# A change to a kernel

A Trainium2 kernel in raw Bass. Each change is traced through the code before it is run; then its result is given, and at the end why.

## The inputs

From the reference program:

~~~python
D_MODEL = 1024
BATCH = 1
SEQ = 256
DEPTH = 2
RMS_EPS = 1e-6
CONV_WIDTH = 4
N_BRANCH = 3
LRU_WIDTH = 1024
LRU_BLOCKS = 16
LRU_BLOCK_DIM = LRU_WIDTH // LRU_BLOCKS
LRU_C = 8.0
GDN_HEADS = 8
GDN_DK = 128
GDN_DV = 128
GDN_QK_WIDTH = GDN_HEADS * GDN_DK
GDN_V_WIDTH = GDN_HEADS * GDN_DV
GDN_CHUNK = 64
RWKV_HEADS = 16
RWKV_HD = 64
RWKV_WIDTH = RWKV_HEADS * RWKV_HD
RWKV_DECAY_RANK = 64
RWKV_ICLR_RANK = 64
RWKV_GATE_RANK = 128
RWKV_GN_EPS = 64e-5
RWKV_SIZES = (RWKV_WIDTH, RWKV_WIDTH, RWKV_WIDTH, RWKV_DECAY_RANK, RWKV_ICLR_RANK, RWKV_GATE_RANK)
RWKV_IN_WIDTH = sum(RWKV_SIZES)
RWKV_OFFSETS = tuple(sum(RWKV_SIZES[:i + 1]) for i in range(len(RWKV_SIZES) - 1))
IN_SIZES = (LRU_WIDTH, LRU_WIDTH, 2 * GDN_QK_WIDTH + GDN_V_WIDTH, GDN_V_WIDTH, GDN_HEADS, GDN_HEADS, RWKV_IN_WIDTH, N_BRANCH * D_MODEL)
IN_WIDTH = sum(IN_SIZES)
IN_OFFSETS = tuple(sum(IN_SIZES[:i + 1]) for i in range(len(IN_SIZES) - 1))
PEER_HEADS = 8
PEER_NKEYS = 128
~~~

The reference program's inputs, by name, type and shape:

~~~text
x: float32 [1, 256, 1024]
norm_mix_w: float32 [2, 1024]
norm_ffn_w: float32 [2, 1024]
final_norm_w: float32 [1024]
w_in: float32 [2, 1024, 12560]
lru_conv_w: float32 [2, 4, 1024]
lru_conv_b: float32 [2, 1024]
lru_w_a: float32 [2, 16, 64, 64]
lru_b_a: float32 [2, 1024]
lru_w_x: float32 [2, 16, 64, 64]
lru_b_x: float32 [2, 1024]
lru_lambda: float32 [2, 1024]
gdn_conv_w: float32 [2, 4, 3072]
gdn_a_log: float32 [2, 8]
gdn_dt_bias: float32 [2, 8]
gdn_norm_w: float32 [2, 128]
rwkv_mu: float32 [2, 3328]
rwkv_w0: float32 [2, 1024]
rwkv_w_up: float32 [2, 64, 1024]
rwkv_a0: float32 [2, 1024]
rwkv_a_up: float32 [2, 64, 1024]
rwkv_g_up: float32 [2, 128, 1024]
rwkv_k_k: float32 [2, 1024]
rwkv_k_a: float32 [2, 1024]
rwkv_r_k: float32 [2, 16, 64]
rwkv_lnx_w: float32 [2, 1024]
rwkv_lnx_b: float32 [2, 1024]
merge_b: float32 [2, 3072]
p_lru: float32 [2, 1024, 1024]
p_gdn: float32 [2, 1024, 1024]
p_rwkv: float32 [2, 1024, 1024]
w_out: float32 [2, 1024, 1024]
peer_wq: float32 [2, 1024, 2048]
peer_keys: float32 [2, 8, 2, 128, 128]
peer_u: float32 [2, 16384, 1024]
peer_v: float32 [2, 16384, 1024]
~~~

## The kernel

This version passes the check below. Parts that the changes do not touch are left out, as marked.

~~~python
import math
from collections import namedtuple
from contextlib import ExitStack
import concourse.bass as bass
from concourse import mybir
F32 = mybir.dt.float32
U32 = mybir.dt.uint32
F32R = mybir.dt.float32r
ALU = mybir.AluOpType
ACT = mybir.ActivationFunctionType
AX = mybir.AxisListType
P = 128
T = 256
D = 1024
KT = D // P
NB = T // P
# ... lines 17 to 38 left out
        self.sem, self.book, self.name, self.looped, self.n = sem, book, name, looped, 0
# ... lines 40 to 45 left out
    def one(self, label=None):
        self.n += 1
        if label:
            self.book[self.name, label] = self.n
        return 1
# ... lines 51 to 55 left out
    def at(self, label, i=0):
        return (i + 1) * self.per() + self.index(label) if self.looped else self.index(label)
    def before(self, label, i):
        return i * self.per() + self.index(label)
    def now(self, i=0):
        assert self.n > 0
        return (i + 1) * self.per() + self.n if self.looped else self.n
# ... lines 63 to 66 left out
def _program(nc, ctx, A, out, book):
# ... lines 68 to 84 left out
        at = sum(n for other, n in CONST_COLS[:[x for x, _ in CONST_COLS].index(name)])
        v = made_of_shapes[:, at:at + dict(CONST_COLS)[name]]
        return v.rearrange("p (x c) -> p x c", c=P) if kw.get("rows") else v
    ident = const("ident")
    ones = const("ones")
    blk64 = const("blk64")
    upto = const("upto")
    after = const("after")
# ... lines 93 to 105 left out
    banks = [ctx.enter_context(nc.psum_tensor(f"bank{i}", [P, 512], F32)) for i in range(8)]
# ... lines 107 to 129 left out
    ya, yb, yc = base(KT, T), base(KT, T), base(KT, T)
# ... lines 131 to 133 left out
    class MixNorm:
# ... lines 135 to 176 left out
        def scalar(self, a, w, between=lambda n: None):
            V, S, hw, rs = self.V, self.S, self.hw, self.rs
            def weighted(ks):
                for k in ks:
                    a.activation(hw[:, k], h[:, k], ACT.Copy, scale=w[:, k:k + 1]).then_inc(S.sem, S.one(f"hw{k}"))
# ... lines 182 to 184 left out
            a.activation(rs, rs, ACT.Sqrt).then_inc(S.sem, S.one("root"))
            weighted(range(self.FIRST, KT))
            between(1)
        def vector(self, v, between=lambda: None):
            V, E, S, rs = self.V, self.E, self.S, self.rs
            self.square(v, 3).then_inc(V.sem, V.one("sq3"))
            v.wait_ge(E.sem, E.at("ss"))
            v.tensor_scalar(rs, self.ss, 1.0 / D, EPS, ALU.mult, ALU.add).then_inc(V.sem, V.one("ms"))
            between()
            v.wait_ge(S.sem, S.at("root"))
            v.reciprocal(rs, rs).then_inc(V.sem, V.one("rs"))
# ... lines 196 to 222 left out
    def turn(te, ps, n):
        for _ in range(n):
            te.matmul(ps[:, 0:P], ident, ident, start=True, stop=True)
    def project(te, ps, slot, x=None, ks=range(KT)):
        x = xn if x is None else x
        for k in ks:
            mm = te.matmul(ps, ring[:, slot, k * P:(k + 1) * P], x[:, k, :], start=(k == 0), stop=(k == KT - 1))
        return mm
    class Split:
# ... lines 232 to 240 left out
        def rest(self, v, raw, n, parity, halves=(0, 1)):
            for half in halves:
                v.wait_ge(self.high, 2 * n + half + 1)
                v.tensor_tensor(f32r(w_parts[:, 1, parity, self.cols(half)]), raw[:, self.cols(half)],
                                w_parts[:, 0, parity, self.cols(half)], ALU.subtract).then_inc(self.low, 1)
        def free(self, sp, n):
            sp.wait_ge(self.low, 2 * n + 2)
        def project(self, te, ps, n, parity, part, x_parts=x_parts):
            for k in range(2 * part, 2 * part + 2):
                self.project_k(te, ps, n, parity, k, x_parts)
        def project_k(self, te, ps, n, parity, k, x_parts=x_parts):
# ... lines 252 to 261 left out
            engine.wait_ge(self.used, self.PRIME + 2 * n + 2)
        def skip(self, engine, sem, n, tiles, prime=0):
            engine.wait_ge(sem, prime + 2 * n)
            engine.sem_inc(sem, 2 * tiles)
    def softplus_exp(a, S, x, e, tag):
# ... lines 267 to 273 stand in the diff
        v.wait_ge(V.sem, V.now())
        v.tensor_tensor(z, z, e, ALU.mult).then_inc(V.sem, V.one())
        v.wait_ge(V.sem, V.now())
# ... lines 277 to 290 stand in the diff
            self.pload = lru_params
            self.par, self.wax = gdn_made.lru_par, gdn_made.lru_gates
            self.small = gdn_made.lru_small
            r = Region(LRU_GATES_AT)
            self.rr, self.ii = r(KT, T), r(KT, T)
# ... lines 296 to 298 left out
            self.c = {n: k for k, n in enumerate(LRU_COLS)}
# ... lines 300 to 314 left out
                k, x = divmod(m, 2)
                bias = self.c[("ba", "bx")[x]]
                a.wait_ge(self.E.sem, self.E.at(self.name(m)))
                a.activation((self.rr, self.ii)[x][:, k, :], banks[self.BANKS[m]][:, 0:T], ACT.Sigmoid, bias=self.par[:, k, bias:bias + 1])\
                    .then_inc(self.S.sem, self.S.one(self.name(m)))
# ... lines 320 to 331 stand in the diff
            for k in ks:
                v.wait_ge(S.sem, S.at(f"r{k}"))
                v.tensor_scalar(rr[:, k, :], rr[:, k, :], spl[:, k:k + 1], LRU_C, ALU.mult, ALU.mult).then_inc(V.sem, V.one(f"nla{k}"))
        def scalar(self, a, tile, decays, rates):
            V, S, rr, aa, bb = self.V, self.S, self.rr, self.aa, self.bb
            a.wait_ge(V.sem, V.at(f"nla{KT - 1}"))
            a.activation(bb, rr, ACT.Tanh).then_inc(S.sem, S.one("tanh"))
            a.activation(aa, rr, ACT.Exp, scale=-1.0).then_inc(S.sem, S.one("a"))
# ... lines 340 to 342 left out
            a.activation(rr, rr, ACT.Exp, scale=-2.0).then_inc(S.sem, S.one("a2"))
# ... lines 344 to 347 left out
            a.activation(ya, ya, ACT.Gelu_apprx_tanh).then_inc(S.sem, S.one("gelu"))
# ... lines 349 to 352 left out
        def vector(self, v, tile, decays):
# ... lines 354 to 363 left out
            for n in range(2):
                ks = slice(n * KT // 2, (n + 1) * KT // 2)
                v.tensor_tensor(bb[:, ks], bb[:, ks], ii[:, ks], ALU.mult).then_inc(V.sem, V.one("bx"))
# ... lines 367 to 375 left out
            v.tensor_tensor(ya, ya, rr, ALU.mult).then_inc(V.sem, V.one("ya"))
# ... lines 377 to 381 left out
    def invert64_pe(te, E, S, V, G, i, NLM, T_, TT, X, bX, bY, bYT, fill, whole=False, apart=False, inside=None):
# ... lines 383 to 416 left out
    def invert64_vec(v, E, V, i, T_, TT, bY, bYT, fill, whole=None):
# ... lines 418 to 445 left out
    lru = Lru()
# ... lines 447 to 475 left out
    def rwkv_phase(l):
# ... lines 477 to 479 left out
        V, S, E, G = steps("rwB_vec", True), steps("rwB_act", True), steps("rwB_pe", True), steps("rwB_pool", True)
        VF, SF, EF = steps("rwF_vec", True), steps("rwF_act", True), steps("rwF_pe", True)
# ... lines 482 to 499 left out
        small = r_(2 * P)
        lmu, lom = r_(2), r_(2)
        Z = r_(3, T)
        assert r_.at_ == LRU_GATES_AT
        WA, SG = r_(T), r_(T)
        (kkr, sq, sg, cs, cm, Pm, Pp, Pi, rs, aa, kk, kf, kp, nb) = (r_(T) for _ in range(14))
# ... lines 506 to 523 left out
        b2, b3, b4, b5, b6, b7 = banks[2:8]
# ... lines 525 to 537 left out
        def sync(sp):
# ... lines 539 to 541 left out
            sp.dma_start(small, A["rwkv_up"][l, 0]).then_inc(loaded[3], 16)
# ... lines 543 to 561 left out
            def other_tiles(i, ahead):
                sp.wait_ge(E.sem, E.before("gate", i))
                sp.dma_start(small, A["rwkv_up"][l, i]).then_inc(loaded[3], 16)
# ... lines 565 to 591 left out
        def pe_piece(te, i, j, first=False):
# ... lines 593 to 601 left out
        def pe_gates(te, i):
            te.wait_ge(loaded[3], 16 * i + 16)
            te.matmul(b5[:, 0:T], small[0:64, 0:P], WA[0:64, :], start=True, stop=True).then_inc(EA.sem, EA.one("w"))
            te.matmul(b6[:, 0:T], small[64:128, 0:P], WA[64:128, :], start=True, stop=True).then_inc(EA.sem, EA.one("a"))
        def pe_sums(te, i):
            te.wait_ge(SA.sem, SA.at(step_of("a", i), i))
            te.wait_ge(VA.sem, VA.at(step_of("sq", i), i))
            te.matmul(b6[:, 0:T], blk64, sq, start=True, stop=True).then_inc(EA.sem, EA.one("ss"))
        def act_gates(a, i):
            a.wait_ge(VA.sem, VA.before("KR", i))
            a.wait_ge(EA.sem, EA.at("a", i))
            a.activation(sg, b5[:, 0:T], ACT.Sigmoid, bias=col(i, "w0")).then_inc(SA.sem, SA.one("sg"))
            a.activation(aa, b6[:, 0:T], ACT.Sigmoid, bias=col(i, "a0")).then_inc(SA.sem, SA.one("a"))
        def act_decays(a, i):
            a.wait_ge(VA.sem, VA.at(step_of("cm", i), i))
            a.activation(Pp, cs, ACT.Exp, scale=-DECAY).then_inc(SA.sem, SA.one("Pp"))
            a.activation(Pm, cm, ACT.Exp, scale=-DECAY).then_inc(SA.sem, SA.one("Pm"))
            a.activation(Pi, cs, ACT.Exp, scale=DECAY).then_inc(SA.sem, SA.one("Pi"))
        def act_roots(a, i):
            a.wait_ge(VA.sem, VA.at(step_of("rs0", i), i))
            a.activation(rs, rs, ACT.Sqrt).then_inc(SA.sem, SA.one("rs"))
        def vec_decays(v, i):
# ... lines 624 to 626 left out
            v.tensor_tensor(cm, cs, sg, ALU.subtract).then_inc(VA.sem, VA.one("cm"))
# ... lines 628 to 630 left out
        def vec_squares(v, i):
            v.wait_ge(VA.sem, VA.at("shift1", i))
            v.tensor_scalar(kkr, Z[:, 1], col(i, "k_k"), None, ALU.mult).then_inc(VA.sem, VA.one())
            v.tensor_tensor(kp, Z[:, 1], kf, ALU.mult).then_inc(VA.sem, VA.one("kp"))
            v.wait_ge(VA.sem, VA.now(i))
            v.tensor_tensor(sq, kkr, kkr, ALU.mult).then_inc(VA.sem, VA.one("sq"))
        def vec_sums(v, i):
            v.wait_ge(EA.sem, EA.at("ss", i))
            v.tensor_scalar(rs, b6[:, 0:T], EPS, None, ALU.add).then_inc(VA.sem, VA.one("rs0"))
        def vec_bonus(v, i):
            v.scalar_tensor_tensor(rk, Z[:, 0], col(i, "r_k"), kp, ALU.mult, ALU.mult).then_inc(VA.sem, VA.one("rk"))
        def vec_roots(v, i, half):
            at = slice(half * P, half * P + P)
            v.wait_ge(SA.sem, SA.at(step_of("rs", i), i))
            v.reciprocal(rs[:, at], rs[:, at]).then_inc(VA.sem, VA.one())
        def vec_key(v, i):
            v.wait_ge(VA.sem, VA.now(i))
            v.tensor_tensor(kk, kkr, rs, ALU.mult).then_inc(VA.sem, VA.one())
# ... lines 649 to 658 left out
        def vec_queries(v, i):
            two = lambda x: x.rearrange("p (b c) -> p b c", b=NB)
            v.tensor_tensor(KR[:, :, 1], two(Z[:, 0]), two(Pp), ALU.mult).then_inc(VA.sem, VA.one())
# ... lines 662 to 666 left out
        def pe_side(te, i, what, ks, more):
            ps = f_bank[int(what[1])]
            for k in ks:
                if k == 0:
                    if what == "f1":
                        te.wait_ge(SF.sem, SF.before("f3", i))
                    elif what == "f0":
                        te.wait_ge(*((VA.sem, VA.at("shift1", i + 1)) if more else lru.gate_done(9)))
                    elif what == "f2":
                        te.wait_ge(*((VA.sem, VA.at("shift2", i + 1)) if more else lru.gate_done(12)))
                    else:
                        te.wait_ge(SF.sem, SF.at({"f3": "f0", "f4": "f2"}[what], i))
                n = SIDES.index(what)
                if n < 2:
                    if k % (KT // 2) == 0:
                        te.wait_ge(side_rest, 4 * i + 2 * n + k // (KT // 2) + 1)
                    w_hi, w_lo = f32r(side_high[:, n, k * P:(k + 1) * P]), f32r(side_low[:, n, k * P:(k + 1) * P])
                    x_hi, x_lo = (f32r(x_parts[:, x, k]) for x in range(2))
                    te.matmul(ps, w_hi, x_hi, start=(k == 0), stop=False)
                    te.matmul(ps, w_hi, x_lo, start=False, stop=False)
                    mm = te.matmul(ps, w_lo, x_hi, start=False, stop=(k == KT - 1))
                    if k == KT - 1:
                        mm.then_inc(EF.sem, EF.one(what))
                else:
                    W.project_k(te, ps, tile(what, i), parity(what, i), k)
# ... lines 692 to 712 left out
        def pool_side_rest(g, i, n):
            for half in range(2):
                g.wait_ge(side_rounded, 4 * i + 2 * n + half + 1)
                g.tensor_tensor(f32r(side_low[:, n, W.cols(half)]), ring[:, F_SLOT + n, W.cols(half)],
                                side_high[:, n, W.cols(half)], ALU.subtract).then_inc(side_rest, 1)
        def act_side(a, i, n):
# ... lines 719 to 722 left out
            if n == 0:
                a.activation(ya[:, i], f_bank[n], ACT.Copy).then_inc(SF.sem, SF.one("f0"))
            elif n == 1:
                a.activation(yb[:, i], f_bank[n], ACT.Identity, bias=lru_par[:, i, lc["cb"]:lc["cb"] + 1],
                             scale=lru_par[:, i, lc["w3"]:lc["w3"] + 1]).then_inc(SF.sem, SF.one("f1"))
# ... lines 728 to 737 left out
        def act_piece(a, i, s):
            if s == 2:
                a.wait_ge(V.sem, V.before("bv", i))
                a.wait_ge(E.sem, E.before("vT", i))
# ... lines 742 to 744 left out
            a.activation(Z[:, s, :], ps_of(s, i), ACT.Copy, scale=col(i, "om_" + "rkv"[s])).then_inc(SA.sem, SA.one(f"z{s}"))
# ... lines 746 to 749 left out
        def pe_body(te, i, more):
            def fill(lev, y):
                if more:
                    pe_piece(te, i + 1, 2 * lev + y)
                elif lev and y == 0:
                    if lev == 1:
                        te.wait_ge(SF.sem, SF.before("f4", i))
                        te.wait_ge(VF.sem, VF.at("tap3", i))
                        te.wait_ge(lru.pload, 32)
# ... lines 759 to 774 left out
            mm.then_inc(E.sem, E.one("vT"))
            te.matmul(b6[:, T:2 * T], small[:, P:2 * P], SG, start=True, stop=True).then_inc(E.sem, E.one("gate"))
# ... lines 777 to 810 left out
            def first_fill(lev, y):
                if (lev, y) == (1, 0):
                    te.matmul(b7[:, 0:T], blk64, rk, start=True, stop=True).then_inc(E.sem, E.one("bonus"))
# ... lines 814 to 835 left out
            for q in range(T // CH):
                b, hf = divmod(q, 2)
                if q:
# ... lines 839 to 843 left out
                    if q == 1 and not more:
                        te.wait_ge(*lru.gate_done(10))
                    te.matmul(b5[:, 0:P], KR[:, b, 0], St, start=True, stop=True).then_inc(E.sem, E.one(f"R{q}"))
# ... lines 847 to 917 left out
        def act_body(a, i, more):
# ... lines 919 to 951 left out
            a.activation(BK, b5[:, :].rearrange("p (m c) -> p m c", m=4), ACT.Copy).then_inc(S.sem, S.one("BK"))
            a.wait_ge(E.sem, E.at("vT", i))
# ... lines 954 to 958 left out
            a.activation(gt, b6[:, T:2 * T], ACT.Copy).then_inc(S.sem, S.one("gate"))
# ... lines 960 to 963 left out
            a.activation(T_, b5[:, 0:4 * CH].rearrange("p (m c) -> p m c", m=4), ACT.Copy).then_inc(S.sem, S.one("invT"))
            a.wait_ge(E.sem, E.at("AV", i))
            a.activation(AVO, b6[:, :].rearrange("p (m c) -> p m c", m=4), ACT.Copy).then_inc(S.sem, S.one("AVO"))
            invert64_act(a, E, S, i, X, b2, fill)
            for q in range(T // CH):
                a.wait_ge(E.sem, E.at(f"U{q}", i))
                rows = halves[q % 2]
                a.activation(UX[rows, q % 2], b7[rows, 0:P], ACT.Copy).then_inc(S.sem, S.one(f"U{q}"))
# ... lines 972 to 993 left out
        def scalar(a):
            norm.scalar(a, norm_w[:, 2 * l], lambda n: act_round(a, 0, "k", halves=(n,)))
            a.activation(norm.root, ones[:, 0:1], ACT.Tanh).then_inc(S0.sem, S0.one("table"))
            def high(half):
                ks = slice(half * KT // 2, (half + 1) * KT // 2)
                norm.half_ready(a, half)
                a.activation(f32r(x_parts[:, 0, ks]), xn[:, ks], ACT.Copy).then_inc(x_high, 1)
            def lora(s):
                a.wait_ge(V0.sem, V0.at(f"z{s}"))
                a.activation((WA, SG)[s], (rk, kf)[s], ACT.Copy, scale=lom[:, s:s + 1]).then_inc(S0.sem, S0.one(f"l{s}"))
# ... lines 1004 to 1030 left out
        def vec_body(v, i, more):
            def fill(n):
                if more and n == 2:
                    vec_decays(v, i + 1)
                if n == 2:
                    if more:
                        vec_piece(v, i + 1, 0)
# ... lines 1038 to 1043 stand in the diff
                    vec_piece(v, i + 1, 1)
# ... lines 1045 to 1050 stand in the diff
                    vec_rest(v, i, "f0", (1,))
            if more:
                VA.begin()
            VF.begin()
            V.begin()
            for x, (dst, bk) in enumerate(((G1, (b2, b4)), (G2, (b3, b7)))):
                v.wait_ge(E.sem, E.at(f"g{x}", i))
                for hh in range(2):
                    v.tensor_tensor(dst[:, 2 * hh:2 * hh + 2].rearrange("p b x c -> p b (x c)"),
                                    bk[hh][:, 0:NB * P].rearrange("p (b c) -> p b c", b=NB),
                                    rmask64.rearrange("p x c -> p (x c)").unsqueeze(1).to_broadcast([P, NB, P]),
                                    ALU.mult).then_inc(V.sem, V.one(f"m{x}{hh}"))
                if x == 0:
                    v.wait_ge(V.sem, V.now(i))
                    v.tensor_tensor(TT, G1[:, :, 0], lmask64[:, 0].unsqueeze(1).to_broadcast([P, 4, CH]), ALU.mult)\
                        .then_inc(V.sem, V.one())
                    v.wait_ge(V.sem, V.now(i))
                    v.tensor_tensor(TT, TT, ident64.unsqueeze(1).to_broadcast([P, 4, CH]), ALU.add)\
# ... lines 1069 to 1073 left out
            v.tensor_tensor(bv, b7[:, 0:T], Z[:, 2], ALU.mult).then_inc(V.sem, V.one("bv"))
            if more:
                vec_rest(v, i + 1, "k")
            v.wait_ge(S.sem, S.at("invT", i))
            invert64_vec(v, E, V, i, T_, TT, b3, b4, fill)
            def out_add(q):
                b, hf = divmod(q, 2)
                rows = halves[hf]
# ... lines 1082 to 1089 stand in the diff
                if q:
                    v.wait_ge(E.sem, E.at(f"R{q}", i))
                    v.tensor_tensor(Rs[rows], b5[rows, 0:P], AVO[rows, b], ALU.add).then_inc(V.sem, V.one(f"R{q}"))
                    if not more:
                        lru.vector_logs(v, range(3 * q - 3, min(3 * q, KT)))
# ... lines 1095 to 1107 left out
            bc = lambda x: x.unsqueeze(2).to_broadcast([P, 4, HD])
# ... lines 1109 to 1124 left out
            v.reciprocal(va4, va4).then_inc(V.sem, V.one())
# ... lines 1126 to 1132 left out
            v.tensor_scalar(y, b4[:, 0:T], col(i, "ln_w"), col(i, "ln_b"), ALU.mult, ALU.add).then_inc(V.sem, V.one("y0"))
# ... lines 1134 to 1136 left out
            v.tensor_tensor(yc[:, i], y, gt, ALU.mult).then_inc(V.sem, V.one("y2"))
# ... lines 1138 to 1144 left out
        def vector(v):
            norm.vector(v, lambda: vec_rest(v, 0, "k", (0,)))
            def whole(s):
                v.wait_ge(E0.sem, E0.at(f"lora{s}"))
                v.tensor_tensor((rk, kf)[s], banks[2 + s][:, 0:T], norm.rs, ALU.mult).then_inc(V0.sem, V0.one(f"z{s}"))
# ... lines 1150 to 1154 left out
            def low(half):
                ks = slice(half * KT // 2, (half + 1) * KT // 2)
                norm.half_ready(v, half)
                v.wait_ge(x_high, half + 1)
                v.tensor_tensor(f32r(x_parts[:, 1, ks]), xn[:, ks], x_parts[:, 0, ks], ALU.subtract).then_inc(x_low, 1)
# ... lines 1160 to 1176 left out
            v.tensor_scalar(kkr, Z[:, 1], col(0, "k_k"), None, ALU.mult).then_inc(VA.sem, VA.one())
# ... lines 1178 to 1186 left out
            v.tensor_tensor(kp, Z[:, 1], kf, ALU.mult).then_inc(VA.sem, VA.one())
# ... lines 1188 to 1227 left out
    def gdn_phase(l, rwkv):
# ... lines 1229 to 1231 left out
        V, S, E, G = steps("gdB_vec", True), steps("gdB_act", True), steps("gdB_pe", True), steps("gdB_pool", True)
        VG, EG = steps("gdG_vec", True), steps("gdG_pe", True)
# ... lines 1234 to 1241 left out
        st = r_(4, 4)
        GZ = r_(2, T)
        rs = r_(8)
# ... lines 1245 to 1247 left out
        GB = r_(2, 4, P)
        RB = r_(8, P)
        KQ = r_(4, 2, P)
        KN, DT = r_(4, P), r_(4, P)
        assert r_.at_ == lru.gates_end
        Z = r_(8, T)
        assert r_.at_ == LRU_DECAYS_AT
        DTs, DTi, eg, nkbe, qe = (r_(4, P) for _ in range(5))
        NLT, QKT, Kt, Vt = r_(4, P), r_(4, P), r_(4, P), r_(4, P)
# ... lines 1257 to 1265 left out
        b2, b3, b4, b5, b6, b7 = banks[2:8]
        four = lambda b: b[:, :].rearrange("p (m c) -> p m c", m=4)
        qs = Z[:, 0:2].rearrange("p h (b c) -> p (h b) c", b=NB)
        ks = Z[:, 2:4].rearrange("p h (b c) -> p (h b) c", b=NB)
        bc4 = lambda x: x.unsqueeze(1).to_broadcast([P, 4, P])
        def sync(sp):
# ... lines 1272 to 1274 left out
            for i in range(1, NI):
# ... lines 1276 to 1281 left out
                if i > 1:
                    sp.wait_ge(EG.sem, EG.before("g3", i - 1))
                    tile_g(sp, l, i - 1, 3)
                for n in range(3):
                    sp.wait_ge(EG.sem, EG.before(f"g{n}", i))
# ... lines 1287 to 1290 left out
            sp.wait_ge(EG.sem, EG.before("g3", NI - 1))
# ... lines 1292 to 1295 left out
            for n in range(4):
                sp.wait_ge(EG.sem, EG.at(f"g{n}", NI - 1))
# ... lines 1298 to 1301 left out
        ps_g = [banks[n % 2][:, 0:T] for n in range(4)]
        def pe_piece(te, i, s, parts=range(4), first=False):
            for part in parts:
# ... lines 1305 to 1313 left out
                if first:
                    mm = project(te, ps_of(s, i), s % 4, ks=range(2 * part, 2 * part + 2))
                    if part == 3:
                        mm.then_inc(EA.sem, EA.one(f"z{s}"))
                else:
                    W.project(te, ps_a[s], 8 * i + s, s % 2, part)
        def act_round(a, i, s):
            a.wait_ge(loaded[s % 4], 32 * i + 16 * (s // 4) + 16)
# ... lines 1322 to 1328 stand in the diff
            elif n == 1:
                te.wait_ge(VG.sem, VG.before("g3", i))
            elif n == 2:
                te.wait_ge(VG.sem, VG.at("g0", i))
            elif more:
# ... lines 1334 to 1340 stand in the diff
            v.tensor_tensor(z, z, ps_g[n], ALU.mult).then_inc(VG.sem, VG.one(f"g{n}"))
        def act_piece(a, i, s, first=False):
            if s == 0:
                a.wait_ge(V.sem, V.before("kb", i))
                a.wait_ge(E.sem, E.before("vT", i))
# ... lines 1346 to 1349 left out
            if s < 6:
                w3 = par[:, 2 * i + s % 2, 4 * (s // 2) + 3:4 * (s // 2) + 4]
                a.activation(Z[:, s, :], ps_of(s, i), ACT.Copy, scale=w3).then_inc(SA.sem, SA.one(f"z{s}"))
            else:
                a.activation(Z[:, s, :], ps_of(s, i), ACT.Copy).then_inc(SA.sem, SA.one(f"z{s}"))
        def vec_piece(v, i, s):
# ... lines 1356 to 1358 left out
            for sh in (1, 2, 3):
# ... lines 1360 to 1362 left out
                v.scalar_tensor_tensor(Z[:, s, sh:T], ps_of(s, i)[:, 0:T - sh], par[:, 2 * i + s % 2, tap:tap + 1],
                                       Z[:, s, sh:T], ALU.mult, ALU.add).then_inc(VA.sem, VA.one(f"tap{sh}_{s}"))
        def pe_body(te, i, more):
            def fill(n, y):
# ... lines 1367 to 1369 left out
                    pe_piece(te, i + 1, n, (range(3), range(3, 4))[y])
                elif n and (y == 0 or n > 5):
                    if (n, y) == (1, 0):
                        te.wait_ge(VG.sem, VG.at("g1", i))
                    turn(te, ps_g[1], 2)
# ... lines 1375 to 1400 stand in the diff
            mm.then_inc(E.sem, E.one("kT"))
            te.wait_ge(V.sem, V.at("kb", i))
            for q in range(4):
                bk = (b2, b3)[q // 2]
                mm = te.matmul(bk[:, (q % 2) * T:(q % 2 + 1) * T], KN[:, q], KQ[:, q], start=True, stop=True)
                if q % 2:
                    mm.then_inc(E.sem, E.one(f"g{q // 2}"))
            pe_side(te, i, 2, more)
            te.wait_ge(S.sem, S.at("eg", i))
            te.wait_ge(V.sem, V.at("TT0", i))
            te.sem_inc(passed, 1)
            for q in range(4):
                for rows in halves:
                    mm = te.matmul(b4[rows, q * CH:(q + 1) * CH], TT[rows, q], ident64[rows], start=True, stop=True)
# ... lines 1415 to 1421 left out
            invert64_pe(te, E, S, V, G, i, NLM, T_, TT, X, b5, b2, b3, level_fill, whole=True, apart=True)
            te.wait_ge(V.sem, V.at("inv5T", i))
            te.sem_inc(passed, 1)
            for q in range(4):
                mm = te.matmul(b5[64:128, q * CH:(q + 1) * CH], NLT[0:64, q, 64:128], T_[0:64, q], start=True, stop=True)
# ... lines 1427 to 1436 left out
            te.wait_ge(S.sem, S.at("Vt", i))
            two = lambda b: b[:, 0:2 * P].rearrange("p (h c) -> p h c", h=2)
            for hh in range(2):
                mm = te.matmul(two(b6)[:, hh], TW[:, 2 * hh], Vt[:, 2 * hh], start=True, stop=True)
# ... lines 1441 to 1443 left out
            for hh in range(2):
                mm = te.matmul(two(b4)[:, hh], Kt[:, 2 * hh], Us[:, hh], start=True, stop=True)
            mm.then_inc(E.sem, E.one("S"))
            for hh in range(2):
                mm = te.matmul(two(b7)[:, hh], QKT[:, 2 * hh], Us[:, hh], start=True, stop=True)
            mm.then_inc(E.sem, E.one("O0"))
            te.wait_ge(S.sem, S.at("S", i))
            for hh in range(2):
                mm = te.matmul(two(b5)[:, hh], nkbe[:, 2 * hh + 1], St[:, hh], start=True, stop=True)
            mm.then_inc(E.sem, E.one("R"))
            fill(7, 1)
            te.wait_ge(V.sem, V.at("R", i))
            for hh in range(2):
                mm = te.matmul(two(b6)[:, hh], TW[:, 2 * hh + 1], Rs[:, hh], start=True, stop=True)
# ... lines 1458 to 1464 left out
            pe_side(te, i, 3, more)
            te.wait_ge(V.sem, V.at("on", i))
            for hh in range(2):
                for b in range(NB):
                    mm = te.transpose(four(b3)[:, 2 * hh + b], O[:, b, hh], ident)
            mm.then_inc(E.sem, E.one("yT"))
            if not more:
                turn(te, b4, 5)
            E.end()
            EG.end()
        def tensor(te):
            te.wait_ge(pload, 64)
            E.prime(te)
            EG.prime(te)
# ... lines 1479 to 1486 left out
            te.wait_ge(*lru.gate_done(2 * KT - 1))
            for s in range(8):
                if s == 3:
                    te.wait_ge(V0.sem, V0.at("g"))
                    te.matmul(b3[:, 0:16], upto, GA[:, 0], start=True, stop=True)
# ... lines 1492 to 1494 left out
            te.wait_ge(lru.V.sem, lru.V.at("ya"))
# ... lines 1496 to 1499 left out
        def act_body(a, i, more):
# ... lines 1501 to 1503 left out
                if more:
                    act_piece(a, i + 1, n)
            if more:
                SA.begin()
# ... lines 1508 to 1526 stand in the diff
            a.wait_ge(E.sem, E.at("T0", i))
            a.activation(T_, b4[:, 0:4 * CH].rearrange("p (m c) -> p m c", m=4), ACT.Copy).then_inc(S.sem, S.one("invT"))
            fill(0)
            invert64_act(a, E, S, i, X, b5, fill)
            a.wait_ge(E.sem, E.at("inv6X", i))
            a.activation(X[64:128], b5[64:128, 0:4 * CH].rearrange("p (m c) -> p m c", m=4), ACT.Copy).then_inc(S.sem, S.one("inv6X"))
# ... lines 1533 to 1535 left out
            a.activation(Us, two(b6), ACT.Copy).then_inc(S.sem, S.one("U0"))
            a.wait_ge(E.sem, E.at("S", i))
            a.activation(St, two(b4), ACT.Copy).then_inc(S.sem, S.one("S"))
            a.wait_ge(E.sem, E.at("O0", i))
            a.activation(O[:, 0], two(b7), ACT.Copy).then_inc(S.sem, S.one("O0"))
            a.wait_ge(E.sem, E.at("U1", i))
            a.activation(Us, two(b6), ACT.Copy).then_inc(S.sem, S.one("U1"))
# ... lines 1543 to 1550 left out
        def scalar(a):
            def decays():
                a.activation(ea, rows[:, 0], ACT.Exp).then_inc(S0.sem, S0.one("ea"))
# ... lines 1554 to 1557 left out
            def rates():
# ... lines 1559 to 1563 left out
                a.activation(GA[:, 3], b3[:, 16:32], ACT.Exp).then_inc(S0.sem, S0.one("erev"))
# ... lines 1565 to 1570 left out
            lru.scalar(a, lambda s: act_piece(a, 0, s, first=True), decays, rates)
# ... lines 1572 to 1575 left out
        def vec_body(v, i, more):
# ... lines 1577 to 1579 left out
                if more:
                    vec_piece(v, i + 1, n)
            if more:
                VA.begin()
            VG.begin()
# ... lines 1585 to 1592 stand in the diff
                vec_rest(v, i + 1, 0)
            v.wait_ge(E.sem, E.at("ss", i))
# ... lines 1595 to 1607 stand in the diff
            v.scalar_tensor_tensor(KQ[:, :, 1], qs, GDN_SCALE, four(b3), ALU.mult, ALU.mult).then_inc(V.sem, V.one())
# ... lines 1609 to 1614 stand in the diff
            v.tensor_tensor(DTi, DT, bc4(gmask[:, 1]), ALU.mult).then_inc(V.sem, V.one())
            v.wait_ge(V.sem, V.now(i))
            for x, bk in enumerate((b2, b3)):
                ps = bk[:, :].rearrange("p (m x c) -> p m x c", m=2, x=2)
                v.wait_ge(E.sem, E.at(f"g{x}", i))
# ... lines 1620 to 1622 left out
            for rows in halves:
                v.tensor_tensor(TT[rows], NLT[rows, :, rows], lmask64[rows, 0].unsqueeze(1).to_broadcast([CH, 4, CH]), ALU.mult)\
                    .then_inc(V.sem, V.one())
            v.wait_ge(V.sem, V.now(i))
            v.tensor_tensor(TT, TT, ident64.unsqueeze(1).to_broadcast([P, 4, CH]), ALU.add).then_inc(V.sem, V.one("TT0"))
# ... lines 1628 to 1630 left out
            for x, bk in enumerate((b2, b3)):
                ps = bk[:, :].rearrange("p (m x c) -> p m x c", m=2, x=2)
                v.tensor_tensor(QKT[:, 2 * x:2 * x + 2], ps[:, :, 1], DTi[:, 2 * x:2 * x + 2], ALU.mult)\
                    .then_inc(V.sem, V.one("QKT"))
            v.wait_ge(S.sem, S.at("eg", i))
            v.scalar_tensor_tensor(nkbe, KQ[:, :, 0], -1.0, eg, ALU.mult, ALU.mult).then_inc(V.sem, V.one())
            v.tensor_tensor(qe, KQ[:, :, 1], eg, ALU.mult).then_inc(V.sem, V.one("qe"))
# ... lines 1638 to 1644 left out
            v.wait_ge(E.sem, E.at("R", i))
            v.wait_ge(S.sem, S.at("Vt", i))
            v.tensor_tensor(Rs, two(b5), Vt.rearrange("p (h b) c -> p h b c", h=2)[:, :, 1], ALU.add).then_inc(V.sem, V.one("R"))
            fill(7)
            v.wait_ge(S.sem, S.at("O1", i))
            v.tensor_tensor(eg, O4, O4, ALU.mult).then_inc(V.sem, V.one())
            v.wait_ge(V.sem, V.now(i))
            v.tensor_reduce(va4, eg, AX.X, ALU.add).then_inc(V.sem, V.one())
# ... lines 1653 to 1655 left out
            v.reciprocal(va4, va4).then_inc(V.sem, V.one())
            v.wait_ge(V.sem, V.now(i))
            v.tensor_tensor(O4, O4, va4.unsqueeze(2).to_broadcast([P, 4, P]), ALU.mult).then_inc(V.sem, V.one("on"))
# ... lines 1659 to 1666 left out
        def vector(v):
            def decays():
# ... lines 1669 to 1672 left out
                softplus_log(v, V0, al, e0, z0, z1, m0, e0)
# ... lines 1674 to 1726 left out
    def ffn_weighted(a, S, l, k):
        a.activation(ffn_hw[:, k], h[:, k], ACT.Copy, scale=norm_w[:, 2 * l + 1, k:k + 1]).then_inc(S.sem, S.one(f"hw{k}"))
    merge_rows, merge_act, merge_split = steps("wo_vec"), steps("mg_act"), Split("mg")
    PLAIN, MERGE_TILES = 2, 2 * KT - 2
    def merge_phase(l):
        V, V2, S = steps("mg_vec"), merge_rows, merge_act
        E, V0 = steps("mg_pe"), steps("mg0_vec")
# ... lines 1734 to 1754 left out
        def tensor(te):
            te.sem_inc(W.used, W.PRIME)
            for s in range(PLAIN):
                te.wait_ge(merge_loaded[s], 16)
                project(te, banks[s][:, 0:T], s, yb).then_inc(E.sem, E.one(f"z{s}"))
# ... lines 1760 to 1795 left out
        def vector(v):
            for n in range(2):
                v.wait_ge(y_high, n + 1)
                v.tensor_tensor(f32r(x_parts[:, 1, some(n)]), yb[:, some(n)], x_parts[:, 0, some(n)], ALU.subtract).then_inc(y_low, 1)
# ... lines 1800 to 1858 left out
    def peer_topk_phase(l, gate):
# ... lines 1860 to 1862 left out
        V, S, E = steps("tk_vec"), peer_slots, steps("tk_pe")
# ... lines 1864 to 1889 left out
        def gpsimd(g):
            g.wait_ge(SN.sem, SN.at("hw7"))
            g.wait_ge(VN.sem, VN.at("rs"))
            scaled(g, slice(BY_VEC, KT)).then_inc(GN.sem, GN.one("x"))
        def vector(v):
# ... lines 1895 to 1915 left out
            v.reciprocal(ffn_rs, ffn_rs).then_inc(VN.sem, VN.one("rs"))
# ... lines 1917 to 1919 left out
            for i in range(NB):
# ... lines 1921 to 1933 left out
                v.tensor_tensor(gate, best, best[:, :, 0:1].to_broadcast([P, PH, TOPK]), ALU.subtract).then_inc(V.sem, V.one(f"e{i}"))
# ... lines 1935 to 1958 left out
                v.reciprocal(gsum, gsum).then_inc(V.sem, V.one())
                v.wait_ge(V.sem, V.now())
                v.tensor_tensor(gate, gate, gsum.unsqueeze(2).to_broadcast([P, PH, TOPK]), ALU.mult).then_inc(V.sem, V.one(f"gate{i}"))
# ... lines 1962 to 1973 left out
        def scalar(a):
# ... lines 1975 to 1977 left out
            def weights_out(i):
                a.wait_ge(V.sem, V.at(f"e{i}"))
                a.activation(out_gate[i], out_gate[i], ACT.Exp, scale=ffn_rs_tok[:, i:i + 1]).then_inc(S.sem, S.one(f"exp{i}"))
# ... lines 1981 to 2017 left out
        def tensor(te):
# ... lines 2019 to 2053 left out
            te.wait_ge(VN.sem, VN.at("rs"))
# ... lines 2055 to 2065 left out
            for i in range(NB):
                for m in (range(EARLY_FIRST), range(EARLY_FIRST, EARLY))[i]:
                    early(m)
                for n, src in enumerate((out_e1, out_e2, out_gate)):
# ... lines 2070 to 2074 left out
                    te.transpose(slot_banks[n][:, 0:P], flat(src[i]), ident).then_inc(E.sem, E.one(f"t{n}_{i}"))
# ... lines 2076 to 2078 left out
    def peer_gate_phase(l, expert):
# ... lines 2080 to 2127 left out
        def weigh(a_, i, r):
            a_.wait_ge(cols_vec, FIRST + 8 * i + r + 1)
            for u in range(4):
                a_.activation(cols(r)[:, u], cols(r)[:, u], ACT.Copy, scale=slotg[:, bass.ds(32 * i + 4 * r + u, 1)]).then_inc(cols_act, 1)
# ... lines 2132 to 2135 left out
        def scalar(a_):
            def group(i, r):
# ... lines 2138 to 2143 left out
                if r % 4 == 3:
                    n = r // 4
                    a_.wait_ge(tile_done, FIRST + 2 * i + n + 1)
                    a_.activation(kept[:, bass.ds(2 * i + n, 1)], banks[4 + n][:, 0:T].unsqueeze(1), ACT.Gelu_apprx_tanh).then_inc(tile_out, 1)
# ... lines 2148 to 2162 left out
    def peer_expert_phase(l):
# ... lines 2164 to 2327 left out
        def vector(v):
            def low_u(a, r):
                for n in range(2):
                    v.wait_ge(u_high, FIRST + 2 * (a + r) + n + 1)
                    v.tensor_tensor(f32r(u_lo[:, half(n)]), u_raw[:, r % 2, half(n)], u_hi[:, half(n)], ALU.subtract).then_inc(u_low, 1)
            def low_v(kind, a, r, halves=range(2)):
                values_left(v, kind, a, r, halves)
            def low_act(kind, a, r):
                s = r % 2
                v.wait_ge(a_high, FIRST + base[kind] + a + r + 1)
                v.tensor_tensor(f32r(act_low[:, s]), act[s] if kind != "early" else GATES[:, of(FIRST_EARLY + a, r)].rearrange("p j t -> p (j t)"),
                                act_high[:, s], ALU.subtract).then_inc(a_low, 1)
            def kept_step(a, r):
                v.wait_ge(a_low, FIRST + a + r - 1)
                v.tensor_tensor(act[r % 2].unsqueeze(1), kept[:, of(a, r)], GATES[:, of(a, r)], ALU.mult).then_inc(gated, 1)
# ... lines 2343 to 2345 left out
            def low_x(a, r):
                v.wait_ge(x_high, FIRST + a + r + 1)
                v.tensor_tensor(f32r(xlow[:, of(a, r)]), xf[:, of(a, r)], xhigh[:, of(a, r)], ALU.subtract).then_inc(x_low, 1)
# ... lines 2349 to 2357 left out
            def new_step(a, r):
                v.wait_ge(gelu, FIRST + a + r + 1)
                v.tensor_tensor(act[r % 2].unsqueeze(1), act[r % 2].unsqueeze(1), GATES[:, of(KEPT + a, r)], ALU.mult).then_inc(gated, 1)
# ... lines 2361 to 2484 left out
    with nc.Block() as block:
# ... lines 2486 to 2496 left out
        def _(sp):
            for half in range(2):
                ks = slice(half * KT // 2, (half + 1) * KT // 2)
# ... lines 2500 to 2530 left out
    at = 0
# ... lines 2532 to 2592 left out
~~~

## The check

Each version is built for the chip and then run in the instruction-level simulator with its race detector on. The run must end, and the outputs must be finite and agree with the reference within bounds. A version can fail by a data race, a semaphore race, a deadlock, NaN or inf, wrong values, a read of memory that it has not written, or a refusal by the build. The simulator fills memory that was never written with NaN and refuses most reads of bytes that still belong to an earlier tile.

## Change 1, to the kernel above

~~~diff
--- before.py
+++ after.py
@@ -267,7 +267,7 @@
         a.activation(e, x, ACT.Abs).then_inc(S.sem, S.one())
         a.wait_ge(S.sem, S.now())
         a.activation(e, e, ACT.Exp, scale=-1.0).then_inc(S.sem, S.one(tag + "_e"))
-    def softplus_log(v, V, x, e, z, z2, p, m):
+    def softplus_log_begin(v, V, e, z, z2, p):
         v.tensor_scalar(z, e, 2.0, None, ALU.add).then_inc(V.sem, V.one())
         v.wait_ge(V.sem, V.now())
         v.reciprocal(z, z).then_inc(V.sem, V.one())
@@ -277,14 +277,20 @@
         v.tensor_tensor(z2, z, z, ALU.mult).then_inc(V.sem, V.one())
         v.wait_ge(V.sem, V.now())
         v.tensor_scalar(p, z2, 1.0 / 17, None, ALU.mult).then_inc(V.sem, V.one())
-        for k in range(7, 0, -1):
+    def softplus_log_terms(v, V, z2, p, ks):
+        for k in ks:
             v.wait_ge(V.sem, V.now())
             v.scalar_tensor_tensor(p, p, 1.0 / (2 * k + 1), z2, ALU.add, ALU.mult).then_inc(V.sem, V.one())
+    def softplus_log_end(v, V, x, z, p, m):
         v.wait_ge(V.sem, V.now())
         v.scalar_tensor_tensor(p, p, 1.0, z, ALU.add, ALU.mult).then_inc(V.sem, V.one())
         v.tensor_scalar(m, x, 0.0, None, ALU.max).then_inc(V.sem, V.one())
         v.wait_ge(V.sem, V.now())
         v.scalar_tensor_tensor(p, p, 2.0, m, ALU.mult, ALU.add).then_inc(V.sem, V.one())
+    def softplus_log(v, V, x, e, z, z2, p, m):
+        softplus_log_begin(v, V, e, z, z2, p)
+        softplus_log_terms(v, V, z2, p, range(7, 0, -1))
+        softplus_log_end(v, V, x, z, p, m)
     class Lru:
         def __init__(self):
             self.V, self.S, self.E = steps("lru_vec"), steps("lru_act"), steps("lru_pe")
@@ -320,12 +326,18 @@
         def scalar_rates(self, a):
             a.wait_ge(self.pload, 32)
             softplus_exp(a, self.S, self.par[:, :, self.c["lam"]], self.small[1], "sp")
-        def vector_rates(self, v):
+        def vector_rates_begin(self, v):
+            x, e, z, z2, p, m = self.small
             v.wait_ge(self.pload, 32)
             v.tensor_scalar(self.small[0], self.par[:, :, self.c["lam"]], -1.0, None, ALU.mult).then_inc(self.V.sem, self.V.one("neg"))
             v.wait_ge(self.S.sem, self.S.at("sp_e"))
             v.wait_ge(self.V.sem, self.V.now())
-            softplus_log(v, self.V, *self.small)
+            softplus_log_begin(v, self.V, e, z, z2, p)
+            softplus_log_terms(v, self.V, z2, p, range(7, 4, -1))
+        def vector_rates_end(self, v):
+            x, e, z, z2, p, m = self.small
+            softplus_log_terms(v, self.V, z2, p, range(4, 0, -1))
+            softplus_log_end(v, self.V, x, z, p, m)
             v.wait_ge(self.V.sem, self.V.now())
         def vector_logs(self, v, ks):
             V, S, spl, rr = self.V, self.S, self.small[4], self.rr
@@ -1038,6 +1050,7 @@
                         vec_rest(v, i + 1, "v")
                     else:
                         W.skip(v, W.low, tile("r", NI), 3)
+                        lru.vector_rates_begin(v)
                 if more and n == 3:
                     vec_factors(v, i + 1)
                 if more and n == 4:
@@ -1045,6 +1058,8 @@
                     vec_squares(v, i + 1)
                 if n == 4:
                     vec_rest(v, i, "f0", (0,))
+                    if not more:
+                        lru.vector_rates_end(v)
                 if more and n == 4:
                     vec_sums(v, i + 1)
                 if n == 5:
@@ -1082,8 +1097,6 @@
                 v.wait_ge(E.sem, E.at(f"O{q}", i))
                 v.wait_ge(S.sem, S.at("AVO", i))
                 v.tensor_tensor(O[rows, b], O[rows, b], OB[hf][rows, 0:P], ALU.add).then_inc(V.sem, V.one(f"o{q}"))
-            if not more:
-                lru.vector_rates(v)
             for q in range(T // CH):
                 b, hf = divmod(q, 2)
                 rows = halves[hf]
@@ -1322,7 +1335,7 @@
             W.round(a, ring[:, s % 4], 8 * i + s, s % 2)
         def vec_rest(v, i, s):
             W.rest(v, ring[:, s % 4], 8 * i + s, s % 2)
-        def pe_side(te, i, n, more):
+        def pe_side(te, i, n, more, ks=range(KT)):
             te.wait_ge(loaded_g[n], 16 * i + 16)
             if n == 0:
                 te.wait_ge(SA.sem, SA.at("z7", i))
@@ -1334,7 +1347,9 @@
                 te.wait_ge(SA.sem, SA.at("z6", i + 1))
             else:
                 te.wait_ge(VG.sem, VG.at("g1", i))
-            project(te, ps_g[n], 4 + n, (ya, yc)[n // 2]).then_inc(EG.sem, EG.one(f"g{n}"))
+            mm = project(te, ps_g[n], 4 + n, (ya, yc)[n // 2], ks)
+            if ks[-1] == KT - 1:
+                mm.then_inc(EG.sem, EG.one(f"g{n}"))
         def vec_side(v, i, n):
             v.wait_ge(EG.sem, EG.at(f"g{n}", i))
             z = zg[:, (0, 2)[n // 2], 2 * i + n % 2]
@@ -1375,26 +1390,26 @@
             EG.begin()
             E.begin()
             pe_side(te, i, 0, more)
-            turn(te, b6, 5)
+            pe_side(te, i, 1, more, range(0, 2))
             te.wait_ge(V.sem, V.before("y", i))
             te.wait_ge(V.sem, V.at("sq", i))
             for n in range(8):
                 h, b = divmod(n, NB)
                 mm = te.matmul(b2[:, n:n + 1], sq[:, h, b * P:(b + 1) * P], ones[:, 0:1], start=True, stop=True)
             mm.then_inc(E.sem, E.one("ss"))
-            for x, (bk, m) in enumerate(((b4, upto), (b5, ident))):
-                for q in range(4):
-                    mm = te.matmul(four(bk)[:, q], GB[:, x, q], m, start=True, stop=True)
-                mm.then_inc(E.sem, E.one(("gcrow", "brow")[x]))
             for q in range(4):
                 mm = te.transpose(four(b7)[:, q], Z[:, 4 + q // 2, (q % 2) * P:(q % 2 + 1) * P], ident)
             mm.then_inc(E.sem, E.one("vT"))
+            for x, bk in enumerate((b4, b5)):
+                for q in range(4):
+                    mm = te.transpose(four(bk)[:, q], st[:, (2, 1)[x], q:q + 1].to_broadcast([P, P]), ident)
+                mm.then_inc(E.sem, E.one(("gcrow", "brow")[x]))
             te.wait_ge(V.sem, V.at("RB", i))
             for x, bk in enumerate((b2, b3)):
                 for q in range(4):
-                    mm = te.matmul(four(bk)[:, q], RB[:, (4, 0)[x] + q], ident, start=True, stop=True)
+                    mm = te.transpose(four(bk)[:, q], rs[:, (4, 0)[x] + q:(4, 0)[x] + q + 1].to_broadcast([P, P]), ident)
                 mm.then_inc(E.sem, E.one(("rsk", "rsq")[x]))
-            pe_side(te, i, 1, more)
+            pe_side(te, i, 1, more, range(2, KT))
             te.wait_ge(V.sem, V.at("KN", i))
             for q in range(4):
                 mm = te.transpose(four(b6)[:, q], KN[:, q], ident)
@@ -1508,19 +1523,19 @@
             S.begin()
             a.wait_ge(SA.sem, SA.at("z7", i))
             a.wait_ge(VA.sem, VA.at("tap3_5", i))
+            a.activation(Z[:, 0:6], Z[:, 0:6], ACT.Silu).then_inc(S.sem, S.one("silu"))
             a.wait_ge(V.sem, V.before("y", i))
-            a.activation(Z[:, 0:6], Z[:, 0:6], ACT.Silu).then_inc(S.sem, S.one("silu"))
             a.activation(GZ, Z[:, 6:8], ACT.Silu).then_inc(S.sem, S.one("siluz"))
             if more:
                 act_round(a, i + 1, 0)
             a.wait_ge(V.sem, V.at("rs0", i))
             a.activation(rs, rs, ACT.Sqrt).then_inc(S.sem, S.one("rs"))
+            a.wait_ge(E.sem, E.at("gcrow", i))
+            a.activation(eg, four(b4), ACT.Exp).then_inc(S.sem, S.one("eg"))
+            for q in range(4):
+                a.activation(Vt[:, q], four(b7)[:, q], ACT.Copy, scale=st[:, 1, q:q + 1]).then_inc(S.sem, S.one("Vt"))
             a.wait_ge(V.sem, V.at("DT0", i))
             a.activation(DT, DT, ACT.Exp).then_inc(S.sem, S.one("DT"))
-            a.activation(eg, four(b4), ACT.Exp).then_inc(S.sem, S.one("eg"))
-            a.wait_ge(E.sem, E.at("vT", i))
-            for q in range(4):
-                a.activation(Vt[:, q], four(b7)[:, q], ACT.Copy, scale=st[:, 1, q:q + 1]).then_inc(S.sem, S.one("Vt"))
             a.wait_ge(E.sem, E.at("kT", i))
             for q in range(4):
                 a.activation(Kt[:, q], four(b6)[:, q], ACT.Copy, scale=st[:, 3, q:q + 1]).then_inc(S.sem, S.one("Kt"))
@@ -1585,8 +1600,6 @@
             V.begin()
             v.wait_ge(S.sem, S.before("Kt", i))
             v.tensor_copy(st, GA[:, :, bass.ds(4 * i, 4)]).then_inc(V.sem, V.one("st"))
-            v.wait_ge(V.sem, V.now(i))
-            v.tensor_copy(GB, st[:, 0:2].unsqueeze(3).to_broadcast([P, 2, 4, P])).then_inc(V.sem, V.one("GB"))
             v.wait_ge(S.sem, S.at("silu", i))
             v.tensor_tensor(sq, Z[:, 0:4], Z[:, 0:4], ALU.mult).then_inc(V.sem, V.one("sq"))
             if more:
@@ -1595,13 +1608,7 @@
             v.tensor_scalar(rs, b2[:, 0:8], EPS, None, ALU.add).then_inc(V.sem, V.one("rs0"))
             vec_side(v, i, 0)
             v.wait_ge(S.sem, S.at("rs", i))
-            v.reciprocal(rs, rs).then_inc(V.sem, V.one())
-            v.wait_ge(V.sem, V.now(i))
-            v.tensor_copy(RB, rs.unsqueeze(2).to_broadcast([P, 8, P])).then_inc(V.sem, V.one("RB"))
-            v.wait_ge(E.sem, E.at("gcrow", i))
-            for q in range(4):
-                v.tensor_scalar(DT[:, q], four(b4)[:, q], st[:, 2, q:q + 1], 0.0, ALU.subtract, ALU.min)\
-                    .then_inc(V.sem, V.one("DT0"))
+            v.reciprocal(rs, rs).then_inc(V.sem, V.one("RB"))
             v.wait_ge(E.sem, E.at("rsk", i))
             v.tensor_tensor(KN, ks, four(b2), ALU.mult).then_inc(V.sem, V.one("KN"))
             v.wait_ge(E.sem, E.at("rsq", i))
@@ -1609,6 +1616,10 @@
             v.wait_ge(V.sem, V.now(i))
             v.wait_ge(E.sem, E.at("brow", i))
             v.tensor_tensor(KQ[:, :, 0], KN, four(b5), ALU.mult).then_inc(V.sem, V.one("kb"))
+            v.wait_ge(S.sem, S.at("eg", i))
+            for q in range(4):
+                v.tensor_scalar(DT[:, q], four(b4)[:, q], st[:, 2, q:q + 1], 0.0, ALU.subtract, ALU.min)\
+                    .then_inc(V.sem, V.one("DT0"))
             vec_side(v, i, 1)
             v.wait_ge(S.sem, S.at("DT", i))
             v.tensor_tensor(DTs, DT, bc4(gmask[:, 0]), ALU.mult).then_inc(V.sem, V.one())
~~~

### Trace

1. Hunks in order.
- H1/H2: `softplus_log` is split into begin, terms and end; a wrapper keeps the old name.
- H3: `vector_rates` becomes `vector_rates_begin` (k = 7, 6, 5) and `vector_rates_end` (k = 4..1); `lru.small`, `lru.V`, `lru.S` "sp_e", `pload`.
- H4/H5/H6: RWKV last trip calls begin in `fill(2)` and end in `fill(4)`; the call before the chunk loop goes.
- H7/H8: GDN `pe_side` takes `ks`; EG increments only when `ks[-1] == KT - 1`.
- H9 (PE): `turn(te, b6, 5)` gives way to `pe_side(.., 1, range(0, 2))` on `ps_g[1]` = bank 1; "vT" (b7) moves ahead of "gcrow"/"brow"; b4, b5, b2, b3 are filled by transposes of broadcast `st` and `rs` columns; the side product ends with `range(2, KT)`.
- H10 (ScalarE): the `Z[:, 0:6]` Silu moves above the wait on "y"; "eg" waits on "gcrow"; Vt follows; DT comes last; the wait on "vT" goes.
- H11/H12/H13 (VectorE): GB and RB copies go; label "RB" moves to the reciprocal; DT0 moves after "kb" and waits on "eg".

2. Softplus split. Terms 7, 6, 5 then 4, 3, 2, 1 give the old `range(7, 0, -1)`. The unpacking `x, e, z, z2, p, m = self.small` matches the old `*self.small` order. Each term opens with `v.wait_ge(V.sem, V.now())` on the non-looped `lru.V`, so p is complete across the gap. The GDN caller reaches the wrapper with six operands in the same order.

3. Earlier wait on "sp_e". VectorE now blocks inside `invert64_vec` at fill 2 until ScalarE runs `scalar_rates`. Could ScalarE be waiting there for a later VectorE inversion step? The call site of `scalar_rates` is left out. The label order on `lru.V` stays neg, softplus, then `nla{k}` from the chunk loop, which still follows `invert64_vec`. `vector_logs` reads `small[4]` after the closing wait of `vector_rates_end`.

4. Split side product. `project` sets `start=(k == 0)`, `stop=(k == 7)`. The first call runs k = 0, 1 with `ks[-1]` = 1, so no increment; the second runs 2..7 and increments "g1". EG keeps four increments per trip in order g0, g1, g2, g3. Between the halves, TensorE writes banks 2, 7, 4, 5, 2, 3. The Trainium skill, "PSUM — Partial Sum Buffer", states that a first matmul clears bits only in its own bank, so bank 1's partial sum survives.

5. Who still reads bank 1 at k = 0? `ps_g[3]` is also bank 1; `te.wait_ge(VG.sem, VG.before("g3", i))` covers that read. The branch `elif more: te.wait_ge(SA.sem, SA.at("z6", i + 1))` suggests piece products share this bank. `pe_side(.., 0, ..)` just before waits on `SA.at("z7", i)`, which counts all ScalarE piece copies of trip i. VectorE taps: the printed ScalarE wait names "tap3_5" as the last tap, and pieces 6 and 7 take the plain Copy branch. Whether piece 4 or 5 reads bank 1 depends on `ps_of`/`ps_a`, left out. If it did, piece 6 or 7 overwrote the same parity bank after it, under waits in the unchanged `pe_piece`. The `ring[:, 5]` operand is covered by `loaded_g[1] >= 16 * i + 16`.

6. Could the earlier wait on "g3" of trip i − 1 deadlock? `pe_side(te, i, 3, more)` issues in the previous body, and VectorE's `vec_side(.., 3)` needs only that EG count. No cycle is visible.

7. Values of b4 and b5. A transpose of `st[:, 2, q]` broadcast along the free dimension gives out[r, t] = st[t, 2, q]. The old b4 was GB[:, 0, q]ᵀ·`upto`, the running sum of `st[:, 0]`. DT subtracts `st[:, 2, q]` from b4 as the same quantity per partition, and `matmul(b3[:, 0:16], upto, GA[:, 0])` forms that running sum in the prologue, so slot 2 fits. The b5 source `st[:, 1]` equals the old GB[:, 1] against `ident`. For x = 0, b2 takes `rs[:, 4 + q]` (keys); for x = 1, b3 takes `rs[:, q]`, as RB did.

8. Legality. The new operand is fp32 SBUF, 128 partitions on dim 0, free step 0 with count 128, output fp32 PSUM. Whether a step-0 operand is accepted on TensorE, the Trainium skill does not say. This stays open as a possible build refusal.

9. `st` read by TensorE. Write: label "st"; TensorE waits on `V.at("sq", i)`, a later count of the same semaphore, so "st" is complete. Overwrite in trip i + 1: the copy waits `S.before("Kt", i + 1)`; Kt waited on "kT", a later TensorE count than "brow". The Trainium skill, "TensorE: Matmul & The Clock Gate", states that matmuls start and end in program order. VectorE itself also waited on "brow".

10. `rs` read by TensorE. It waits `V.at("RB", i)`, now the reciprocal. The next write, "rs0" of trip i + 1, follows `E.at("ss", i + 1)`, after "rsq" of trip i. The removed `V.now` wait guarded only the RB copy. The b2 overwrite by "rsk" follows "RB", which follows "rs0", the reader of `b2[:, 0:8]`.

11. Dropped wait on "vT". E order is now ss, vT, gcrow, brow, so waiting for "gcrow" covers b7. Vt's scale `st[:, 1]` is covered by the wait on "rs0", later than "st". The b7 overwrite still follows `V.before("y", i)`.

12. Bank 4 between engines. ScalarE reads b4 at "eg"; VectorE's DT0 waits `S.at("eg", i)`, so the two reads do not overlap. The next b4 write, T0, follows `S.at("eg")` and `V.at("TT0")`, and TT0 follows DT0 on V's count. The `eg` buffer: the old write waited on "DT0"; the new one follows "rs0" of trip i and the wait on "y" of trip i − 1, both after VectorE's use of `eg` as scratch.

13. Cycle test on the new order. ScalarE: rs, eg, Vt, DT (needs DT0), Kt. VectorE: RB, KN, kb, DT0 (needs eg), `vec_side` 1, DTs. TensorE: gcrow precedes the wait on "RB"; g1 needs nothing from DT0; kT needs KN. No edge points backward. Kt waits behind DT0, and no printed TensorE wait before "kb" needs Kt.

14. Silu above the wait on "y". It rewrites `Z[:, 0:6]` in place after `SA.at("z7", i)` and `VA.at("tap3_5", i)`. Trip i − 1's readers of Z were ordered before those piece writes: `act_piece` s = 0 waits on "kb" and "vT". `GZ`, which the previous output step reads, is still written behind "y". `E.before("vT", i)` is looked up by label and follows the new index.

15. `turn(te, b6, 5)` carried no wait or increment. b6's next write, kT, follows "KN". The last-trip `turn(te, ps_g[1], 2)` waits `VG.at("g1", i)`, after the group ends.

16. Weighing. No printed line shows a race, cycle or wrong value. Two points stay open: the step-0 transpose operand (step 8) and the unseen `scalar_rates` position (step 3); neither shows a fault. The riskiest new access is VectorE's read of b4 beside ScalarE's, closed by `v.wait_ge(S.sem, S.at("eg", i))`. The version is expected to pass.

Verdict before the run: it passes the check (chance of passing: 66 in 100).

### Result

The version passed the check. It also gave the right result on a Trainium2 chip.

## Why change 1 passed

A near version failed with a data race:

~~~text
PsumBankConflict: PSUM bank conflict (core 0): DVE READ(bank4) and the earlier Activation READ(bank4) both use PSUM bank 4, partitions 0-31, and nothing orders them: the earlier instruction is Activation instruction #448 and engine DVE is only synchronized with Activation instructions through #447.
Prior Instruction I-3711 : ACT Activation wait:S[gdB_pe]>=R[Activation_tmp_3708] out=[dt.float32@arena_set+16588:[[32768, 128], [1, 512]]] in=[dt.float32@bank4_set:[[512, 128], [1, 512]], 0, 1, 0] func=ActivationFunctionType.Exp  update:S[gdB_act]++1
[cut]
~~~

From that version to this one:

~~~diff
--- before.py
+++ after.py
@@ -1617,5 +1617,5 @@
             v.wait_ge(E.sem, E.at("brow", i))
             v.tensor_tensor(KQ[:, :, 0], KN, four(b5), ALU.mult).then_inc(V.sem, V.one("kb"))
-            v.wait_ge(E.sem, E.at("gcrow", i))
+            v.wait_ge(S.sem, S.at("eg", i))
             for q in range(4):
                 v.tensor_scalar(DT[:, q], four(b4)[:, q], st[:, 2, q:q + 1], 0.0, ALU.subtract, ALU.min)\
~~~

Bank 4 was the weak place. Before the change VectorE read it first (DT0, after `E.at("gcrow", i)`), and ScalarE's `a.activation(eg, four(b4), ACT.Exp)` stood behind `a.wait_ge(V.sem, V.at("DT0", i))`, so the two reads were ordered. The change moves the `eg` activation above that wait; it now waits only on "gcrow".

The near version kept `v.wait_ge(E.sem, E.at("gcrow", i))` in front of DT0. Both readers then waited for the writer and neither waited for the other. VectorE's last printed wait on `S.sem` was "rs". The message matches: an Activation `Exp` reading bank4 after a wait on `gdB_pe`, instruction #448, against a DVE read of bank 4 synchronized only through #447. The DVE instruction is cut from the message; it is likely the first DT0 `tensor_scalar`.

The rule comes from the Trainium skill, "PSUM — Partial Sum Buffer": two engines on one bank × quadrant collide, reads against reads included, and colliding readers mostly get wrong data. The message applies the same rule.

`v.wait_ge(S.sem, S.at("eg", i))` puts DT0 after that activation completes. It also covers the write, since `eg` itself waited on "gcrow". No cycle results: `eg` needs nothing from DT0. The near version on the chip: not run.

The trace in hindsight. Step 12 decided it: it named the two readers of b4 and closed them with `S.at("eg", i)`, the one line that separates this version from the failing one; step 16 ranked that access riskiest.

The result settles both open doubts: the step-0 broadcast operand of the transposes (step 8) built and gave the right result on the chip, and the earlier wait on "sp_e" (step 3) did not deadlock.

Step 5 rested on the left-out `ps_of`/`ps_a` and `pe_piece` waits, step 6 on the left-out position of `vec_side(.., 3)`, step 7 on a guess about which `GA` slot holds the running sum, steps 12 and 14 on the left-out step "y".

To carry over. When a reorder swaps which of ScalarE and VectorE reads a PSUM bank × quadrant first, check that the second reader waits on the first reader's semaphore count, directly or through another engine's wait; both waiting only on the same TensorE write leaves the two reads unordered.
